# A change to a kernel

A Trainium2 kernel in raw Bass. Each change is traced through the code before it is run; then its result is given, and at the end why.

## The inputs

From the reference program:

~~~python
D_MODEL = 1024
BATCH = 1
SEQ = 1024
DEPTH = 1
CHUNK = 64
POOL_WIDTH = D_MODEL // 2
POOL_WINDOWS = (2, 4, 8, 16)
N_POOL_GROUPS = len(POOL_WINDOWS)
POOL_GROUP = POOL_WIDTH // N_POOL_GROUPS
ATTN_WIDTH = D_MODEL - POOL_WIDTH
HEAD_DIM = 64
N_HEADS = ATTN_WIDTH // HEAD_DIM
Q_BLOCK = 128
IN_WIDTH = POOL_WIDTH + 3 * ATTN_WIDTH + N_HEADS
N_EXPERTS = 32
TOP_K = 4
D_EXPERT = D_MODEL
SWIGLU_LIMIT = 7.0
SWIGLU_ALPHA = 1.702
EXPERT_BLOCK = 128
RMS_EPS = 1e-5
kernel_name = 'hybrid_pool_fox_moe_block'
_drawn_inputs = setup_inputs
def setup_inputs(seed: int = 0) -> dict:
    key = jax.random.key(seed)
    ks = jax.random.split(key, 16)
    f32 = jnp.float32
    L = DEPTH
    def nrm(k, shape, scale):
        return jax.random.normal(k, shape, f32) * scale
    return {
        'x': nrm(ks[0], (BATCH, SEQ, D_MODEL), 1.0),
        'g_mix': 1.0 + nrm(ks[1], (L, D_MODEL), 0.05),
        'w_in': nrm(ks[2], (L, D_MODEL, IN_WIDTH), D_MODEL ** -0.5),
        'b_forget': 2.0 + nrm(ks[3], (L, N_HEADS), 0.5),
        'w_pool': nrm(ks[4], (L, N_POOL_GROUPS, POOL_GROUP, POOL_GROUP), POOL_GROUP ** -0.5),
        'pool_scale': 1.0 + nrm(ks[5], (L, POOL_WIDTH), 0.1),
        'w_out': nrm(ks[6], (L, D_MODEL, D_MODEL), D_MODEL ** -0.5),
        'g_ffn': 1.0 + nrm(ks[7], (L, D_MODEL), 0.05),
        'w_router': nrm(ks[8], (L, D_MODEL, N_EXPERTS), D_MODEL ** -0.5),
        'b_router': nrm(ks[9], (L, N_EXPERTS), 0.01),
        'w_up': nrm(ks[10], (L, N_EXPERTS, D_MODEL, 2 * D_EXPERT), D_MODEL ** -0.5),
        'b_up': nrm(ks[11], (L, N_EXPERTS, 2 * D_EXPERT), 0.01),
        'w_down': nrm(ks[12], (L, N_EXPERTS, D_EXPERT, D_MODEL), D_EXPERT ** -0.5),
        'b_down': nrm(ks[13], (L, N_EXPERTS, D_MODEL), 0.01),
        'g_final': 1.0 + nrm(ks[14], (D_MODEL,), 0.05),
    }
def setup_inputs(seed=0):
    import zlib
    import numpy as np
    out = dict(_drawn_inputs(seed))
    spreads = {}
    factors = {'b_up': 8.0, 'b_down': 8.0}
    for name, (base, spread) in spreads.items():
        noise = np.random.default_rng([zlib.crc32(name.encode()), seed]).standard_normal(out[name].shape)
        drawn = base * np.exp(spread * noise) if base else spread * noise
        out[name] = __import__('jax').numpy.asarray(drawn.astype(out[name].dtype))
    for name, factor in factors.items():
        out[name] = (out[name] * factor).astype(out[name].dtype)
    return out
~~~

## The kernel

This version passes the check below. Parts that the changes do not touch are left out, as marked.

~~~python
from contextlib import ExitStack, nullcontext
import numpy as np
import concourse.bass as bass
from concourse import mybir
F32 = mybir.dt.float32
F32R = mybir.dt.float32r
BF16 = mybir.dt.bfloat16
I32 = mybir.dt.int32
U32 = mybir.dt.uint32
ALU = mybir.AluOpType
ACT = mybir.ActivationFunctionType
AX = mybir.AxisListType
P = 128
D = 1024
S = 1024
KT = D // P
# ... lines 17 to 23 left out
NE = 32
TOPK = 4
EPS = 1e-5
LIMIT = 7.0
ALPHA = 1.702
NEG = -1.0e30
CW = 512
NCH = 6
SLOTS = 160
MAX_ITEMS = 57 + 4
ITEMS = 64
WIDTHS = (128, 136, 152, SLOTS)
# ... lines 36 to 42 left out
    def take(self, name, shape, dt, at=None):
        size = 1
        for n in shape[1:]:
            size *= n
        size *= 2 if dt == BF16 else 4
        off = self.at if at is None else at
        if at is None:
            self.at += (size + 31) // 32 * 32
            assert self.at <= self.end, (name, self.at, self.end)
        return self.nc.alloc_sbuf_tensor_at(name, shape, dt, offset=off)
def build(nc, x, g_mix, w_in, b_forget, w_pool, pool_scale, w_out, g_ffn, w_router, b_router,
          w_up, b_up, w_down, b_down, g_final, ident_in, out):
    ctx = ExitStack()
    with ctx:
        def sem(name):
            return ctx.enter_context(nc.semaphore(name))
# ... lines 59 to 68 left out
        raw = [keep.take(f"weights{i}", [P, KT, CW], F32) for i in range(NCH)]
        raw_r = [keep.take(f"weights{i}_r", [P, KT, CW], F32R, at=raw_at + 4 * KT * CW * i) for i in range(NCH)]
# ... lines 71 to 73 left out
        ident = keep.take("ident", [P, P], F32)
        identb = keep.take("identb", [P, P], BF16)
        one = keep.take("one", [P, 1], F32)
# ... lines 77 to 82 left out
        psum = [ps[:, i * 512:(i + 1) * 512] for i in range(8)]
        psum2 = [ps[:, i * 1024:(i + 1) * 1024] for i in range(4)]
        s_raw = [sem(f"chunk_landed{i}") for i in range(NCH)]
        s_pd = sem("item_chunk_used")
# ... lines 87 to 182 left out
        def quarter(t, q):
            return t[:, 2 * q:2 * q + 2, :]
# ... lines 185 to 196 left out
        with nc.Block() as block:
# ... lines 198 to 291 left out
            def evac(eng, n):
                eng.wait_ge(s_g, n + 1)
                if N_U <= n < N_Q:
                    g, half = divmod(n - N_U, 2)
                    if g >= 2:
                        eng.wait_ge(s_uv, POOL_DONE[g - 2])
                    dst = ubuf[g % 2][:, PAD + half * 512:PAD + half * 512 + 512]
                else:
                    if n >= 4:
                        eng.wait_ge(s_st[n % 4], stored_before(n))
                    dst = stage[n % 4][:]
                if n % 2 == 0:
                    eng.activation(dst, psum[n % 4][:], ACT.Copy).then_inc(s_ge[0], 1)
                else:
                    eng.tensor_copy(dst, psum[n % 4][:]).then_inc(s_ge[1], 1)
# ... lines 307 to 317 left out
            def _(act):
# ... lines 319 to 322 left out
                def squares(i):
# ... lines 324 to 328 left out
                    act.activation(rst[:, i:i + 1], ssq[:, i:i + 1], ACT.Sqrt, bias=epsb[:],
                                   scale=1.0 / D).then_inc(s_sq, 1)
# ... lines 331 to 359 left out
                def pool_out(g):
                    for half in range(2):
# ... lines 362 to 364 left out
                        act.activation(pout[g % 2][:, half * 512:half * 512 + 512], psum[6 + half][:], ACT.Copy,
                                       scale=psc[:, g:g + 1]).then_inc(s_pe, 1)
# ... lines 367 to 385 left out
            def _(dve):
# ... lines 387 to 417 left out
                for half in range(2):
                    dve.wait_ge(s_fa, half + 1)
                    dve.scalar_tensor_tensor(out=fz[:, half * 512:half * 512 + 512], in0=psum[6 + half][0:NH, :], scalar=bfc[:],
                                             in1=fln[:, half * 512:half * 512 + 512], op0=ALU.add, op1=ALU.add).then_inc(s_fv, 1)
                dve.wait_ge(s_fv, 2)
                dve.scalar_tensor_tensor(out=fabs[:], in0=fz[:], scalar=-1.0, in1=fz[:],
                                         op0=ALU.mult, op1=ALU.max).then_inc(s_fv, 1)
                def forget_cumulate():
                    dve.wait_ge(s_fa, 4)
                    dve.scalar_tensor_tensor(out=fabs[:], in0=fz[:], scalar=0.0, in1=fln[:],
                                             op0=ALU.min, op1=ALU.subtract).then_inc(s_fv, 1)
                    dve.wait_ge(s_fv, 4)
                    dve.tensor_scalar(fln[:], fabs[:], -1.0, None, ALU.mult).then_inc(s_fx, 1)
                    dve.wait_ge(s_fx, 1)
                    dve.tensor_tensor_scan(negc[:], fln[:], fln[:], 0.0, ALU.add, ALU.max).then_inc(s_fv, 1)
                dve.wait_ge(s_rc, PAD)
                cnt = 4
                for g in range(NG):
# ... lines 436 to 442 left out
                    for lev in range(g + 1):
# ... lines 444 to 448 left out
                        dve.tensor_tensor(dst[:, PAD:], src[:, PAD:], src[:, PAD - w:PAD + S - w],
                                          ALU.add).then_inc(s_uv, 1)
# ... lines 451 to 454 left out
                    dve.scalar_tensor_tensor(out=other[:, PAD:], in0=src[:, PAD:], scalar=1.0 / w,
                                             in1=u[:, PAD:], op0=ALU.mult, op1=ALU.subtract).then_inc(s_uv, 1)
                    cnt += 1
                    dve.wait_ge(s_uv, cnt)
                    dve.tensor_tensor(src[:, PAD:PAD + w - 1], src[:, PAD:PAD + w - 1], rc[:, 0:w - 1], ALU.mult).then_inc(s_uv, 1)
                    cnt += 1
                    dve.wait_ge(s_uv, cnt)
                    dve.tensor_tensor(other[:, PAD:PAD + w - 1], src[:, PAD:PAD + w - 1],
                                      u[:, PAD:PAD + w - 1], ALU.subtract).then_inc(s_uv, 1)
# ... lines 464 to 468 left out
                for n in range(N_Q, GRP):
# ... lines 470 to 475 left out
                    if n == N_Q + 8:
                        dve.wait_ge(s_nh, 1)
                        dve.tensor_tensor(ncl[:], negc[:], nch[:].bitcast(F32), ALU.subtract).then_inc(s_nl, 1)
# ... lines 479 to 635 left out
        with nc.Block() as block:
            @block.sync
            def _(sp):
# ... lines 639 to 641 left out
                sp.dma_start(gfr[:], g_ffn.to_broadcast([P, D])).then_inc(s_mc, 16)
                for half in range(2):
                    sp.dma_start(raw[4 + half][:], pro_chunks[4 + half]).then_inc(s_wo[half], 16)
# ... lines 645 to 654 left out
            def evac_pt(eng, j, n, parity):
                for tb, k0, blocks in banks(n):
# ... lines 657 to 662 left out
                    if parity == 0:
                        eng.activation(dst, src, ACT.Copy).then_inc(s_E[0], 1)
# ... lines 665 to 667 left out
            def _(act):
                act.sem_inc(s_P[0], P_AHEAD[0])
                act.sem_inc(s_P[1], P_AHEAD[1])
                act.sem_inc(s_E[0], 1)
# ... lines 672 to 677 left out
                def round_y(j, part):
                    act.wait_ge(s_yT[part], j + 1)
                    act.activation(four_tiles(ya_hi, j, part), psum[5 + part][:].rearrange("p (a b t) -> p a b t", a=2, b=2),
                                   ACT.Copy).then_inc(s_yh[part], 1)
                exp(0, 0)
                exp(0, 1)
                with act.Fori(0, NH // 2) as j:
                    for n in range(QT):
# ... lines 686 to 692 left out
                        if n == 5:
                            act.wait_ge(s_mc, 32)
                            act.activation(yp_hi[:, bass.ds(j, 1), :], ypool[:, bass.ds(j, 1), :], ACT.Copy).then_inc(s_oh, 1)
                        if n in (9, 13):
# ... lines 697 to 699 left out
                            act.activation(raw_r[half][:, q, :], raw[4 + half][:, q, :], ACT.Copy).then_inc(s_oh, 1)
                round_y(NH // 2 - 1, INNER)
            @block.vector
            def _(dve):
                dve.sem_inc(s_E[1], 1)
                dve.sem_inc(s_yl[OUTER], 1)
                dve.sem_inc(s_yl[INNER], 1)
                dve.sem_inc(s_Oy, 1)
# ... lines 708 to 715 left out
                def y_rows(j, n):
# ... lines 717 to 719 left out
                    dve.tensor_scalar(ytok[:, qi, h2 * HD:(h2 + 1) * HD], psum[7][:, 0:HD], rrs[:, n:n + 1], None,
                                      ALU.mult).then_inc(s_Oy, 1)
                def rest_y(j, part):
                    dve.wait_ge(s_yh[part], j + 1)
                    dve.tensor_tensor(four_tiles(ya_lo, j, part), psum[5 + part][:].rearrange("p (a b t) -> p a b t", a=2, b=2),
                                      four_tiles(ya_hi, j, part).bitcast(F32), ALU.subtract).then_inc(s_yl[part], 1)
                for n in (0, 1, 2):
                    neg_max(0, n)
                with dve.Fori(0, NH // 2) as j:
                    for n in range(QT):
# ... lines 730 to 743 left out
                        if n == 7:
                            dve.wait_ge(s_oh, 3 * j + 1)
                            dve.tensor_tensor(yp_lo[:, bass.ds(j, 1), :], ypool[:, bass.ds(j, 1), :],
                                              yp_hi[:, bass.ds(j, 1), :].bitcast(F32), ALU.subtract).then_inc(s_ol, 1)
                        if n in (11, 15):
# ... lines 749 to 751 left out
                            dve.tensor_tensor(raw_r[4 + half][:, q, :], raw[4 + half][:, q, :],
                                              raw_r[half][:, q, :].bitcast(F32), ALU.subtract).then_inc(s_ol, 1)
# ... lines 754 to 757 left out
            def _(pe):
                pe.sem_inc(s_T, 6)
                pe.sem_inc(s_O, 4)
# ... lines 761 to 839 left out
        s_dl = sem("disp_landed")
        BIGI = 4096
        DISP_CONSTS = 8 + NFULL + len(WIDTHS)
        xr = [m.take(f"x_res{i}", [P, D], F32) for i in range(2)]
        x2 = [m.take(f"x2_{i}", [P, D], F32) for i in range(4)]
        h2r = [m.take(f"h2_row{i}", [P, D], F32) for i in range(4)]
# ... lines 846 to 854 left out
        sqd = m.take("x2_square_dump", [P, D], BF16)
        rst2 = m.take("x2_rstd", [P, NT], F32)
        gsum = m.take("gate_sum", [P, NT, 2], F32)
        ohe = m.take("one_hot", [P, TOPK, NE], F32)
# ... lines 859 to 864 stand in the diff
        s_x2 = sem("x2_done")
        s_xs = sem("x2_squares")
# ... lines 867 to 877 left out
        s_b0 = sem("b_down_zeroed")
        s_bh = sem("b_down_rounded")
# ... lines 880 to 888 left out
        tbf = m.take("item_base", [P, ITEMS], F32)
        nit = m.take("class_last", [NE, NCLS + 2], I32)
# ... lines 891 to 896 stand in the diff
        gq = m.take("count_over", [NE, NFULL], F32)
        hx = m.take("class_below", [NE, NCLS + 1], F32)
# ... lines 899 to 905 left out
        part = m.take("last_part", [NE, ITEMS], F32)
# ... lines 907 to 913 left out
        xg = m.take("xg", [P, KT, SLOTS], F32)
        gl = m.take("glu", [P, 4, SLOTS], F32)
        sg = m.take("glu_sigmoid", [P, 4, SLOTS], F32)
        ln_ = m.take("lin", [P, 4, SLOTS], F32)
        tm = m.take("glu_lin", [P, 4, SLOTS], F32)
# ... lines 919 to 921 left out
        whi = [m.take(f"w_down_rounded{i}", [P, KT, CW], F32R) for i in range(2)]
        ac = [m.take(f"acc{i}", [P, D], F32, at=raw_at + 4 * D * i) for i in range(NT)]
        uh_at = m.at
        uh = m.take("hidden_r", [P, KT, P], F32R)
# ... lines 926 to 929 left out
        dump = m.take("final_dump", [P, D], BF16, at=rows_at)
        sel = m.take("select", [P, NT, 2 * P], BF16)
        pcol = m.take("position_col", [P, NT], F32)
        selx = m.take("expert_select", [P, P], F32R)
# ... lines 934 to 940 left out
        m.at = yp_at + 4 * 4 * S
        ul_at = m.at
# ... lines 943 to 948 stand in the diff
        s_pc = sem("position_col_done")
        s_sel = sem("select_done")
# ... lines 951 to 955 left out
        s_xe = [sem("xg_even_done"), sem("xg_odd_done")]
        s_gn = sem("gate_next_done")
        s_cur = sem("index_gate_now")
# ... lines 959 to 964 stand in the diff
        s_wb = sem("w_down_rest_done")
        s_rd = sem("rest_products")
        s_uh = sem("hidden_r_done")
        s_ul = sem("hidden_rest_done")
# ... lines 969 to 971 left out
        s_bs = sem("expert_select_done")
# ... lines 973 to 978 left out
        s_fo = sem("final_rows")
        s_fs = sem("final_stored")
# ... lines 981 to 986 stand in the diff
            def last_item(eng):
                return eng.value_load(nit[0:1, NCLS:NCLS + 1], min_val=NCLS - 1, max_val=MAX_ITEMS)
            def by_width(eng, ends, item):
                last_narrow = eng.value_load(nit[0:1, NCLS + 1:], min_val=1, max_val=MAX_ITEMS)
                first = 0
                for w, last, blocks in zip((P, *WIDTHS), (last_narrow, *ends), (1, 2, 2, 2, 2)):
                    with eng.Fori(first, last) as i:
                        item(i, w, blocks)
                    first = last
            def before_last(eng, i, w, n_items):
                return eng.If(i + 1 < n_items) if w == WIDTHS[-1] else nullcontext()
            def x_evac(eng, i, parity, blocks=2):
                for r in range(parity, 4, 2):
                    eng.wait_ge(s_xt, 4 * i + r + 1)
                    for b in range(blocks):
                        dst = xg[:, 2 * r:2 * r + 2, b * P:b * P + BLK[b]]
                        src = psum[4 + r][:, 2 * b * P:2 * (b + 1) * P].rearrange("p (k t) -> p k t", k=2)[:, :, 0:BLK[b]]
                        if parity == 0:
                            last = eng.activation(dst, src, ACT.Copy)
                        else:
                            last = eng.tensor_copy(dst, src)
                    last.then_inc(s_xe[parity], 1)
            @block.sync
            def _(sp):
                for i in range(NT):
# ... lines 1012 to 1014 left out
                    if i == 1:
                        sp.dma_start(wr[:], w_router[0].rearrange("(k p) e -> p k e", p=P)).then_inc(s_mc, 16)
                        sp.dma_start(brr[:], b_router.to_broadcast([P, NE])).then_inc(s_mc, 16)
# ... lines 1018 to 1023 stand in the diff
                e0 = sp.value_load(tab[0:1, 0:1], min_val=0, max_val=NE - 1)
                for c in range(NCH):
                    if c == 1:
                        n_items = sp.value_load(nit[0:1, NCLS - 1:NCLS], min_val=NE, max_val=MAX_ITEMS)
                    sp.dma_start(raw[c][:], item_chunk(e0, c)).then_inc(s_raw[c], 16)
                with sp.Fori(0, n_items - 1) as i:
                    e = sp.value_load(tab[0:1, bass.ds(i + 1, 1)], min_val=0, max_val=NE - 1)
                    for c in range(NCH):
                        sp.wait_ge(s_pd, i * NCH + (c + 1))
                        sp.dma_start(raw[c][:], item_chunk(e, c)).then_inc(s_raw[c], 16)
                sp.wait_ge(s_sd, n_items)
                sp.dma_start(gfin[:], g_final.unsqueeze(0).to_broadcast([P, D])).then_inc(s_gf, 16)
                last = last_item(sp)
                for i in range(NT):
                    if i % 4 == 0:
                        sp.wait_ge(s_pd, last * NCH + (1 + i // 4))
# ... lines 1040 to 1044 left out
            def _(pool):
                pool.iota(ioe[:], pattern=[[1, NE]], base=0, channel_multiplier=0,
# ... lines 1047 to 1053 stand in the diff
                pool.affine_select(out=tri[:], in_=onb[:], pattern=[[1, P]], compare_op=ALU.is_gt, fill=0.0,
                                   base=0, channel_multiplier=-1).then_inc(s_dc, 1)
# ... lines 1056 to 1063 left out
                for q, w in enumerate(WIDTHS[:-1]):
# ... lines 1065 to 1071 left out
                for i in range(NT):
# ... lines 1073 to 1079 left out
                    pool.dma_start(h2g_d[i * P:(i + 1) * P, 0:D], h2r[i % 4][:]).then_inc(s_hs[i % 4], 16)
# ... lines 1081 to 1093 left out
                pool.sem_inc(s_sd, 1)
# ... lines 1095 to 1102 left out
                with pool.Fori(0, n_items - 1) as i:
# ... lines 1104 to 1107 left out
                    for b in range(2):
                        pool.indirect_dma_start(out=acc_d, out_offset=bass.IndirectOffsetOnAxis(ap=ixc[0:BLK[b], b:b + 1], axis=0),
                                                in_=yr[b][0:BLK[b], :], in_offset=None, bounds_check=last_row,
                                                oob_is_err=False, compute_op=ALU.add).then_inc(s_sc, 16)
                    pool.wait_ge(s_sc, i * 32 + 32)
                    pool.sem_inc(s_sd, 1)
                pool.wait_ge(s_cur, n_items + 1)
                pool.wait_ge(s_pd, last * NCH + 3)
# ... lines 1116 to 1128 left out
            def _(act):
                def root(i):
# ... lines 1131 to 1135 left out
                    act.activation(tiny[:, 4:5], tiny[:, 3:4], ACT.Sqrt, bias=epsb[:], scale=1.0 / D).then_inc(s_xs, 1)
                def h2_t(i, b):
# ... lines 1138 to 1140 left out
                    act.activation(h2t[i % 2][:, 4 * b:4 * b + 4, :], psum[4 + b][:].rearrange("p (k t) -> p k t", k=4),
                                   ACT.Copy).then_inc(s_te, 1)
                def h2_rows(i):
                    act.wait_ge(s_xi, i + 1)
                    act.activation(h2r[i % 4][:], h2r[i % 4][:], ACT.Copy, scale=rst2[:, i:i + 1]).then_inc(s_h2, 1)
# ... lines 1146 to 1158 left out
                for i in range(NT):
                    last = act.activation(gall[:, i, :], ex[:, i, :], ACT.Copy, accum_out=gsum[:, i, 0:1])
                last.then_inc(s_ex, 1)
                act.wait_ge(s_gv, 2)
# ... lines 1163 to 1188 stand in the diff
                    act.wait_ge(s_rd, 2 * item + 2)
                    for j in range(4):
                        q = slice(32 * j, 32 * j + 32)
                        last = act.activation(yr[1][0:32, 256 * j:256 * j + 256], psum[1][q, 0:256], ACT.Copy, scale=gc[q, 1:2])
                    return last
                def y_evac(i, w):
# ... lines 1195 to 1198 left out
                    for c in (4, 5):
                        act.wait_ge(s_pd, i * NCH + (c + 1))
                        for q in range(2):
                            last = act.activation(yr[0][:, (c - 4) * 512 + q * 256:(c - 4) * 512 + q * 256 + 256],
                                                  psum[2 * (c % 2)][:, q * 256:q * 256 + 256], ACT.Copy, scale=gc[:, 0:1])
                            if q == 0:
# ... lines 1205 to 1211 stand in the diff
                def row_scale(source, j):
                    if j >= 1:
# ... lines 1214 to 1217 left out
                    act.activation(fs[:, NT + 2 + j:NT + 3 + j], fs[:, j:j + 1], ACT.Sqrt, bias=epsb[:],
                                   scale=1.0 / D).then_inc(s_fa2, 1)
# ... lines 1220 to 1233 left out
            def _(dve):
# ... lines 1235 to 1239 left out
                def residual(i, half):
# ... lines 1241 to 1245 left out
                    dve.tensor_tensor(x2[i % 4][:, c], psum[2 * (i % 2) + half][:], xr[i % 2][:, c], ALU.add).then_inc(s_x2, 1)
                def scaled(i, half):
# ... lines 1248 to 1251 left out
                    dve.tensor_tensor(h2r[i % 4][:, c], x2[i % 4][:, c], gfr[:, c], ALU.mult).then_inc(s_hg, 1)
# ... lines 1253 to 1255 left out
                def choose(i):
# ... lines 1257 to 1259 left out
                    dve.scalar_tensor_tensor(out=lg[:, i, :], in0=psum[6 + i % 2][:, 0:NE], scalar=rst2[:, i:i + 1], in1=brr[:],
                                             op0=ALU.mult, op1=ALU.add).then_inc(s_rv, 1)
# ... lines 1262 to 1271 left out
                    with nc.allow_low_precision(reason="a sum of four values that are 0 or 1, one at most 1"):
                        dve.tensor_reduce(msk[:, i, :], ohe[:].rearrange("p j e -> p e j"), AX.X, ALU.add).then_inc(s_rv, 1)
# ... lines 1274 to 1291 left out
                dve.tensor_tensor(ex[:], lg[:], top8[:, :, 0:1].to_broadcast([P, NT, NE]), ALU.subtract).then_inc(s_gl, 1)
# ... lines 1293 to 1306 left out
                dve.tensor_tensor(ex[:], ex[:], msk[:], ALU.mult).then_inc(s_gv, 1)
# ... lines 1308 to 1332 left out
                dve.tensor_scalar(nit[:, NCLS + 1:], cb[:, 0:1], -1.0, None, ALU.add)
# ... lines 1334 to 1338 left out
                done(dve.scalar_tensor_tensor(out=pm, in0=psum[0][:, 0:NT * NE], scalar=1.0, in1=mk,
                                              op0=ALU.add, op1=ALU.mult))
                dve.tensor_scalar(pm, pm, -1.0, None, ALU.add)
                dve.wait_ge(s_dp, 5)
                done(dve.tensor_copy(tab[:], psum[4][:, 0:ITEMS]))
                done(dve.tensor_scalar(tbf[:], psum[4][:, ITEMS:2 * ITEMS], NOBODY, None, ALU.add))
                dve.sem_inc(s_tb, 1)
                def bias_tables():
                    dve.wait_ge(s_dp, 4)
# ... lines 1348 to 1354 stand in the diff
                dve.sem_inc(s_hf, 1)
                dve.memset(gn[:], 0.0).then_inc(s_gn, 1)
                def position_col(i, blocks):
                    slots = P if blocks == 1 else SLOTS
                    e = dve.value_load(tab[0:1, bass.ds(i, 1)], min_val=0, max_val=NE - 1)
                    dve.wait_ge(s_ip, i + 1)
                    dve.tensor_scalar(pcol[:].unsqueeze(2), posm[:, :, bass.ds(e, 1)], tbf[:, bass.ds(i, 1)], None,
                                      ALU.subtract).then_inc(s_pc, 1)
# ... lines 1363 to 1366 left out
                def index(i, blocks):
                    token = psum[4][:, 0:2 * blocks].rearrange("p (b a) -> p b a", a=2)
                    dve.wait_ge(s_ip, i + 2)
                    dve.tensor_scalar(ixs[:, 0:blocks], token[:, :, 0], float(BIGI), None, ALU.add).then_inc(s_is, 1)
                    dve.wait_ge(s_is, i + 1)
                    dve.tensor_tensor(ixn[:, 0:blocks], ixs[:, 0:blocks], token[:, :, 1], ALU.add).then_inc(s_ix, 1)
                def x_in(i, blocks):
# ... lines 1374 to 1377 left out
                    dve.tensor_copy(gn[:, 0:1], rows[0][:, bass.ds(e + D, 1)]).then_inc(s_gn, 2 // blocks)
                    if blocks == 2:
                        for j in range(4):
                            last = dve.tensor_copy(gn[32 * j:32 * j + 32, 1:2], rows[1][0:32, bass.ds(e + D, 1)])
                        last.then_inc(s_gn, 1)
# ... lines 1383 to 1395 stand in the diff
                    if c in GLU:
                        dve.wait_ge(s_hf, 2 * i + part + 1)
                        for t in range(4):
                            last = dve.tensor_scalar(gl[:, t, 0:w], psum[2 * (c % 2) + t // 2][:, (t % 2) * w:(t % 2 + 1) * w],
                                                     bup[:, 4 * part + t, bass.ds(e, 1)], LIMIT, ALU.add, ALU.min)
                        last.then_inc(s_evd, 1)
                        return
                    for t in range(4):
                        last = dve.tensor_scalar(ln_[:, t, 0:w], psum[2 * (c % 2) + t // 2][:, (t % 2) * w:(t % 2 + 1) * w],
                                                 bup[:, KT + 4 * part + t, bass.ds(e, 1)], LIMIT + 1.0, ALU.add, ALU.min)
                    last.then_inc(s_evd, 1)
                    dve.wait_ge(s_evd, 4 * i + c + 1)
                    dve.scalar_tensor_tensor(out=tm[:, :, 0:w], in0=ln_[:, :, 0:w], scalar=1.0 - LIMIT, in1=gl[:, :, 0:w],
                                             op0=ALU.max, op1=ALU.mult).then_inc(s_tm, 1)
                    dve.wait_ge(s_tm, 2 * i + part + 1)
                    dve.wait_ge(s_sg, 2 * i + part + 1)
                    dve.tensor_tensor(hid[:, 4 * part:4 * part + 4, 0:w], tm[:, :, 0:w], sg[:, :, 0:w],
                                      ALU.mult).then_inc(s_hf, 1)
# ... lines 1414 to 1422 left out
                dve.tensor_copy(gn[:, 0:1], rows[0][:, bass.ds(e + D, 1)]).then_inc(s_gn, 1)
                x_evac(dve, 0, 1, 1)
                dve.wait_ge(s_rw[1], 16)
                dve.wait_ge(s_zy, 2)
                def item(i, w, blocks):
# ... lines 1428 to 1433 stand in the diff
                    dve.wait_ge(s_ye, 4 * i + 1)
                    dve.wait_ge(s_eva, 2 * i + 2)
                    dve.wait_ge(s_gn, 2 * i + 2)
# ... lines 1437 to 1462 stand in the diff
                    dve.wait_ge(s_fa2, 2 * j + 2)
                    dve.reciprocal(fs[:, 2 * NT + 4 + j:2 * NT + 5 + j], fs[:, NT + 2 + j:NT + 3 + j]).then_inc(s_fr, 1)
                    dve.wait_ge(s_fr, j + 1)
                    dve.scalar_tensor_tensor(out=dst, in0=src, scalar=fs[:, 2 * NT + 4 + j:2 * NT + 5 + j],
                                             in1=gfin[:], op0=ALU.mult, op1=ALU.mult).then_inc(s_fo, 1)
# ... lines 1468 to 1474 left out
                dve.tensor_tensor(yr[1][0:BLK[1], :], yr[1][0:BLK[1], :], arow[1][0:BLK[1], :], ALU.add).then_inc(s_fy, 1)
                for half in range(2):
                    dve.wait_ge(s_pd, last * NCH + (half + 5))
                    h = slice(half * 512, half * 512 + 512)
                    dve.scalar_tensor_tensor(out=yr[0][:, h], in0=psum[2 * half][:], scalar=gc[:, 0:1], in1=arow[0][:, h],
                                             op0=ALU.mult, op1=ALU.add).then_inc(s_fy, 1)
# ... lines 1481 to 1483 left out
            def _(pe):
                pe.wait_ge(s_mc, 32)
                def out_proj(i, half, between):
# ... lines 1487 to 1492 left out
                    for k in range(KT):
                        hi = yp_hi[:, k, tok] if k < 4 else ya_hi[:, k - 4, tok]
                        lo = yp_lo[:, k, tok] if k < 4 else ya_lo[:, k - 4, tok]
# ... lines 1496 to 1547 left out
                    last = pe.matmul(o, tri[:], msk[:, i, :], start=(i == 0), stop=True)
                last.then_inc(s_dp, 1)
# ... lines 1550 to 1556 stand in the diff
                pe.wait_ge(s_dv, N_ROW)
                pe.matmul(psum[4][:, 0:2 * ITEMS], onf[0:NE, :], row2[:].rearrange("e a i -> e (a i)"), start=True,
                          stop=True).then_inc(s_dp, 1)
                def index_product(i, blocks):
                    pe.wait_ge(s_sel, i + 1)
                    for b in range(blocks):
# ... lines 1563 to 1566 left out
                def x_rows_ready(i):
                    for b in range(2):
                        pe.wait_ge(s_rw[b], 16 * i + 16)
                    pe.wait_ge(s_ix, i + 1)
                def x_transpose(k, blocks=2):
                    for b in range(blocks):
                        c = (2 * b + k % 2) * P
                        last = pe.transpose(psum[4 + k // 2][:, c:c + P], rows[b][:, k * P:(k + 1) * P], ident[:])
                    if k % 2 == 1:
                        last.then_inc(s_xt, 1)
                def group(i, w, c):
                    if c == 0:
                        pe.wait_ge(s_eva, 2 * i + 1)
                        pe.wait_ge(s_xe[0], 2 * i + 2)
                        pe.wait_ge(s_xe[1], 2 * i + 2)
                    elif c == 1:
                        pe.wait_ge(s_eva, 2 * i + 2)
                    else:
                        pe.wait_ge(s_evd, 4 * i + c - 1)
                    pe.wait_ge(s_raw[c], 16 * i + 16)
                    for t in range(4):
                        o = psum[2 * (c % 2) + t // 2][:, (t % 2) * w:(t % 2 + 1) * w]
                        for k in range(KT):
# ... lines 1590 to 1595 stand in the diff
                        for j in range(4):
                            c, n = 4 + j // 2, 256 * (j % 2)
                            last = pe.matmul(psum[1][32 * j:32 * j + 32, 0:256], hid[:, k, P:], raw[c][:, k, n:n + 256],
                                             start=(k == 0), stop=False)
                    if part == 1:
                        for j in range(4):
# ... lines 1602 to 1636 stand in the diff
                pe.wait_ge(s_tb, 1)
                ends = class_ends(pe)
# ... lines 1639 to 1641 left out
                for k in range(KT):
                    x_transpose(k, 1)
                pe.wait_ge(s_bt, 1)
                def item(i, w, blocks):
                    group(i, w, 0)
                    group(i, w, 1)
# ... lines 1648 to 1653 stand in the diff
                        x_rows_ready(i + 1)
                    else:
                        with pe.If(i + 1 < n_items):
# ... lines 1657 to 1663 stand in the diff
def kernel(**inputs):
    import concourse.bacc as bacc
# ... lines 1666 to 1672 left out
    args.append(nc.dram_tensor("out_0", (1, S, D), F32, kind="ExternalOutput").ap())
# ... lines 1674 to 1676 left out
~~~

## The check

Each version is built for the chip and then run in the instruction-level simulator with its race detector on. The run must end, and the outputs must be finite and agree with the reference within bounds. A version can fail by a data race, a semaphore race, a deadlock, NaN or inf, wrong values, a read of memory that it has not written, or a refusal by the build. The simulator fills memory that was never written with NaN and refuses most reads of bytes that still belong to an earlier tile.

## Change 1, to the kernel above

~~~diff
--- before.py
+++ after.py
@@ -859,6 +859,7 @@
         gall = m.take("gates_dense", [P, NT, NE], F32)
         bdn = m2.take("b_down_sb", [P, D], F32)
         ioe = m.take("iota_e", [P, NE], F32)
+        bu2 = m.take("b_up_second_part", [P, D], F32)
         s_io = sem("iota_e_set")
         s_xr = [sem(f"x_res_landed{i}") for i in range(2)]
         s_og = sem("out_proj_done")
@@ -891,6 +892,7 @@
         bup = m.take("b_up_t", [P, 2 * KT, NE], F32)
         bdn_at = m.at
         bdn_r = m.take("b_down_split", [P, D], F32R)
+        bur = m.take("b_up_split", [P, D], F32R)
         pme = m.take("expert_rows", [P, NE], F32)
         moe_at = m.at
         sm = m.take("small", [NE, 8], F32)
@@ -943,6 +945,8 @@
         ul = m.take("hidden_rest", [P, KT, P], F32R)
         arow = [m.take(f"acc_rows{b}", [P, D], F32, at=raw_at + 4 * (KT * CW * 2 + D * b)) for b in range(2)]
         yr = [m.take(f"y_rows{b}", [P, D], F32) for b in range(2)]
+        xl = m.take("xg_rest", [P, KT, P], F32R)
+        xh = m.take("xg_rounded", [P, KT, P], F32R)
         BLK = (P, SLOTS - P)
         s_z = sem("rows_select_zeroed")
         s_zy = sem("y_zeroed")
@@ -959,6 +963,9 @@
         s_evd = sem("up_evacuated")
         s_eva = sem("down_evacuated")
         s_sg = sem("sigmoid_done")
+        s_xh = sem("xg_rounded_done")
+        s_xl = sem("xg_rest_done")
+        s_ht = sem("hidden_transposed")
         s_tm = sem("glu_lin_done")
         s_hf = sem("hidden_done")
         s_wa = sem("w_down_rounded")
@@ -981,6 +988,9 @@
         s_po = sem("last_rows_stored")
         s_gf = sem("g_final_landed")
         GLU = (0, 2)
+        def as_rows(t):
+            return t[:].rearrange("p a s -> p (a s)")[:, 0:CW]
+        gl_rows, sg_rows, ln_rows, tm_rows = as_rows(gl), as_rows(sg), as_rows(ln_), as_rows(tm)
         with nc.Block() as block:
             def class_ends(eng):
                 return [eng.value_load(nit[0:1, c:c + 1], min_val=c + 2, max_val=MAX_ITEMS) for c in range(NCLS)]
@@ -1018,6 +1028,8 @@
                         sp.dma_start(bul[:], b_up[0]).then_inc(s_dl, 16)
                         for r in range(2):
                             sp.dma_start(bdn[r * NE:(r + 1) * NE, :], b_down[0]).then_inc(s_dl, 16)
+                            sp.dma_start(bu2[r * NE:(r + 1) * NE, 0:CW], b_up[0, :, CW:D]).then_inc(s_dl, 16)
+                            sp.dma_start(bu2[r * NE:(r + 1) * NE, CW:], b_up[0, :, D + CW:]).then_inc(s_dl, 16)
                 sp.wait_ge(s_ex, 3)
                 sp.dma_start(h2g_d.rearrange("(i p) r -> p i r", p=P)[:, :, D:ROW], gall[:]).then_inc(s_gs, 16)
                 sp.wait_ge(s_tb, 1)
@@ -1047,7 +1059,8 @@
                           allow_small_or_imprecise_dtypes=True).then_inc(s_io, 1)
                 pool.wait_ge(s_io, 1)
                 pool.memset(bdn[2 * NE:, :], 0.0).then_inc(s_b0, 1)
-                pool.wait_ge(s_b0, 1)
+                pool.memset(bu2[2 * NE:, :], 0.0).then_inc(s_b0, 1)
+                pool.wait_ge(s_b0, 2)
                 pool.memset(onf[:], 1.0).then_inc(s_dc, 1)
                 pool.memset(onb[:], 1.0).then_inc(s_dc, 1)
                 pool.wait_ge(s_dc, 2)
@@ -1163,26 +1176,48 @@
                 for i in range(NT):
                     last = act.activation(gall[:, i, :], ex[:, i, :], ACT.Copy, scale=gsum[:, i, 1:2])
                 last.then_inc(s_ex, 1)
-                act.wait_ge(s_b0, 1)
-                act.wait_ge(s_dl, 48)
+                act.wait_ge(s_b0, 2)
+                act.wait_ge(s_dl, 112)
                 act.wait_ge(s_og, 2 * NT)
                 act.activation(bdn_r[:], bdn[:], ACT.Copy).then_inc(s_bh, 1)
+                act.activation(bur[:, 0:CW], bu2[:, 0:CW], ACT.Copy).then_inc(s_bh, 1)
+                act.activation(bur[:, CW:], bu2[:, CW:], ACT.Identity, bias=one[:]).then_inc(s_bh, 1)
                 act.sem_inc(s_eva, 2)
                 act.sem_inc(s_ye, 1)
                 act.wait_ge(s_tb, 1)
                 ends = class_ends(act)
                 n_items = ends[-1]
-                def round_weights(i, c):
+                def round_weights(i, c, quarters=range(4)):
                     act.wait_ge(s_raw[c], 16 * i + 16)
-                    for q in range(4):
-                        act.activation(quarter(whi[c - 4], q), quarter(raw[c], q), ACT.Copy).then_inc(s_wa, 1)
+                    for q in quarters:
+                        act.activation(quarter(whi[c % 2], q), quarter(raw[c], q), ACT.Copy).then_inc(s_wa, 1)
                 def round_hidden(i, part):
                     act.wait_ge(s_hf, 2 * i + part + 2)
                     act.activation(uh[:, 4 * part:4 * part + 4, :], hid[:, 4 * part:4 * part + 4, 0:P], ACT.Copy).then_inc(s_uh, 1)
-                def sigmoids(i, w):
-                    for part, c in enumerate(GLU):
-                        act.wait_ge(s_evd, 4 * i + c + 1)
-                        act.activation(sg[:, :, 0:w], gl[:, :, 0:w], ACT.Sigmoid, scale=ALPHA).then_inc(s_sg, 1)
+                def sigmoid(i, part, w):
+                    act.wait_ge(s_evd, 4 * i + GLU[part] + 1)
+                    act.activation(sg[:, :, 0:w], gl[:, :, 0:w], ACT.Sigmoid, scale=ALPHA).then_inc(s_sg, 1)
+                def narrow_item(i):
+                    act.wait_ge(s_xe[0], 2 * i + 2)
+                    act.wait_ge(s_xe[1], 2 * i + 2)
+                    act.activation(xh[:], xg[:, :, 0:P], ACT.Copy).then_inc(s_xh, 1)
+                    round_weights(i, 2)
+                    sigmoid(i, 0, P)
+                    round_weights(i, 3)
+                    round_hidden(i, 0)
+                    act.wait_ge(s_evd, 4 * i + 3)
+                    act.activation(sg_rows, gl_rows, ACT.Sigmoid, scale=ALPHA).then_inc(s_sg, 1)
+                    act.wait_ge(s_pd, NCH * i + 3)
+                    round_weights(i, 4)
+                    act.wait_ge(s_pd, NCH * i + 4)
+                    round_weights(i, 5, range(2))
+                    act.wait_ge(s_ht, i + 1)
+                    act.activation(uh[:, 4:, :], psum[1][:].rearrange("p (k t) -> p k t", k=4), ACT.Copy).then_inc(s_uh, 1)
+                    round_weights(i, 5, range(2, 4))
+                def wide_item(i, w):
+                    act.sem_inc(s_wa, 8)
+                    for part in range(2):
+                        sigmoid(i, part, w)
                         round_weights(i, 4 + part)
                         round_hidden(i, part)
                 def y_rest(item):
@@ -1205,7 +1240,10 @@
                                 last.then_inc(s_ye, 2)
                         last.then_inc(s_eva, 1)
                 def item(i, w, blocks):
-                    sigmoids(i, w)
+                    if w == P:
+                        narrow_item(i)
+                    else:
+                        wide_item(i, w)
                     with before_last(act, i, w, n_items):
                         x_evac(act, i + 1, 0, blocks)
                         y_evac(i, w)
@@ -1348,7 +1386,10 @@
                     dve.tensor_copy(bup[:, 0:KT, :], psum[2][:, 0:KT * NE].rearrange("p (t e) -> p t e", t=KT))
                     dve.tensor_scalar(bup[:, KT:, :], psum[2][:, KT * NE:].rearrange("p (t e) -> p t e", t=KT), 1.0, None, ALU.add)
                     dve.tensor_tensor(pme[:], ident[:, 0:NE], ident[:, NE:2 * NE], ALU.add)
-                    dve.wait_ge(s_bh, 1)
+                    dve.wait_ge(s_bh, 3)
+                    dve.tensor_tensor(bur[NE:2 * NE, 0:CW], bu2[NE:2 * NE, 0:CW], bur[NE:2 * NE, 0:CW].bitcast(F32), ALU.subtract)
+                    dve.scalar_tensor_tensor(out=bur[NE:2 * NE, CW:], in0=bu2[NE:2 * NE, CW:], scalar=1.0,
+                                             in1=bur[NE:2 * NE, CW:].bitcast(F32), op0=ALU.add, op1=ALU.subtract)
                     done(dve.tensor_tensor(bdn_r[NE:2 * NE, :], bdn[NE:2 * NE, :], bdn_r[NE:2 * NE, :].bitcast(F32), ALU.subtract))
                     dve.sem_inc(s_bt, 1)
                 dve.sem_inc(s_cur, 1)
@@ -1383,13 +1424,31 @@
                     x_evac(dve, i, 1, blocks)
                 def weight_rest(i, c, quarters):
                     for q in quarters:
-                        dve.wait_ge(s_wa, 8 * i + 4 * (c - 4) + q + 1)
-                        dve.tensor_tensor(quarter(raw_r[c], q), quarter(raw[c], q), quarter(whi[c - 4], q).bitcast(F32),
+                        dve.wait_ge(s_wa, 16 * i + 4 * (c - 2) + q + 1)
+                        dve.tensor_tensor(quarter(raw_r[c], q), quarter(raw[c], q), quarter(whi[c % 2], q).bitcast(F32),
                                           ALU.subtract).then_inc(s_wb, 1)
                 def hidden_rest(i, part):
                     dve.wait_ge(s_uh, 2 * i + part + 1)
                     h = slice(4 * part, 4 * part + 4)
                     dve.tensor_tensor(ul[:, h, :], hid[:, h, 0:P], uh[:, h, :].bitcast(F32), ALU.subtract).then_inc(s_ul, 1)
+                def second_part_rows(i):
+                    dve.wait_ge(s_pd, i * NCH + 3)
+                    dve.wait_ge(s_hf, 2 * i + 2)
+                    dve.tensor_scalar(gl_rows, psum[0][:], LIMIT, None, ALU.min).then_inc(s_evd, 1)
+                    weight_rest(i, 4, range(4))
+                    dve.wait_ge(s_pd, i * NCH + 4)
+                    dve.tensor_scalar(ln_rows, psum[2][:], LIMIT + 1.0, None, ALU.min).then_inc(s_evd, 1)
+                    dve.wait_ge(s_evd, 4 * i + 4)
+                    dve.scalar_tensor_tensor(out=tm_rows, in0=ln_rows, scalar=1.0 - LIMIT, in1=gl_rows,
+                                             op0=ALU.max, op1=ALU.mult).then_inc(s_tm, 1)
+                    dve.wait_ge(s_tm, 2 * i + 2)
+                    dve.wait_ge(s_sg, 2 * i + 2)
+                    dve.tensor_tensor(ln_rows, tm_rows, sg_rows, ALU.mult).then_inc(s_hf, 1)
+                    weight_rest(i, 5, range(2))
+                    dve.wait_ge(s_uh, 2 * i + 2)
+                    dve.tensor_tensor(ul[:, 4:, :], psum[1][:].rearrange("p (k t) -> p k t", k=4), uh[:, 4:, :].bitcast(F32),
+                                      ALU.subtract).then_inc(s_ul, 1)
+                    weight_rest(i, 5, range(2, 4))
                 def evac(i, w, c, e):
                     dve.wait_ge(s_pd, i * NCH + (c + 1))
                     part = c // 2
@@ -1428,6 +1487,12 @@
                     e = dve.value_load(tab[0:1, bass.ds(i, 1)], min_val=0, max_val=NE - 1)
                     with before_last(dve, i, w, n_items):
                         position_col(i + 1, blocks)
+                    if w == P:
+                        dve.wait_ge(s_xh, i + 1)
+                        dve.tensor_tensor(xl[:], xg[:, :, 0:P], xh[:].bitcast(F32), ALU.subtract).then_inc(s_xl, 1)
+                        weight_rest(i, 2, range(3))
+                    else:
+                        dve.sem_inc(s_wb, 8)
                     evac(i, w, 0, e)
                     dve.tensor_copy(selx[:], pme[:, bass.ds(e, 1)].to_broadcast([P, P])).then_inc(s_bs, 1)
                     dve.wait_ge(s_sd, i + 1)
@@ -1437,26 +1502,24 @@
                     dve.wait_ge(s_ix, i + 1)
                     dve.tensor_copy(ixc[:], ixn[:])
                     dve.tensor_copy(gc[:], gn[:]).then_inc(s_cur, 1)
+                    if w == P:
+                        weight_rest(i, 2, range(3, 4))
+                        weight_rest(i, 3, range(4))
                     with before_last(dve, i, w, n_items):
                         index(i + 1, blocks)
-                    for c in range(1, 4):
-                        evac(i, w, c, e)
-                        if c == 1:
-                            if w == P:
-                                weight_rest(i, 4, range(4))
-                            hidden_rest(i, 0)
-                        elif c == 2:
-                            if w == P:
-                                weight_rest(i, 5, range(4))
-                        elif w == P:
-                            hidden_rest(i, 1)
-                        else:
-                            for part in range(2):
-                                dve.wait_ge(s_rd, 2 * i + part + 1)
-                                for down in (4, 5):
-                                    weight_rest(i, down, range(2 * part, 2 * part + 2))
-                                if part == 0:
-                                    hidden_rest(i, 1)
+                    evac(i, w, 1, e)
+                    hidden_rest(i, 0)
+                    if w == P:
+                        second_part_rows(i)
+                    else:
+                        evac(i, w, 2, e)
+                        evac(i, w, 3, e)
+                        for part in range(2):
+                            dve.wait_ge(s_rd, 2 * i + part + 1)
+                            for down in (4, 5):
+                                weight_rest(i, down, range(2 * part, 2 * part + 2))
+                            if part == 0:
+                                hidden_rest(i, 1)
                     with before_last(dve, i, w, n_items):
                         x_in(i + 1, blocks)
                 def scaled_rows(dst, src, j):
@@ -1550,7 +1613,7 @@
                 pe.wait_ge(s_dv, N_CLS)
                 pe.matmul(psum[3][0:NE, 0:NCLS], trif[0:NE, 0:NE], cc[:], start=True, stop=True)
                 pe.matmul(psum[3][0:NE, NCLS:2 * NCLS], onf[0:NE, 0:NE], cc[:], start=True, stop=True).then_inc(s_dp, 1)
-                pe.wait_ge(s_dl, 48)
+                pe.wait_ge(s_dl, 112)
                 for t in range(2 * KT):
                     last = pe.transpose(psum[2][:, t * NE:(t + 1) * NE], bul[:, t * P:(t + 1) * P], ident[0:NE, 0:NE])
                 last.then_inc(s_dp, 1)
@@ -1590,6 +1653,43 @@
                             last = pe.matmul(o, raw[c][:, k, t * P:(t + 1) * P], xg[:, k, 0:w],
                                              start=(k == 0), stop=(k == KT - 1))
                     last.then_inc(s_pd, 1)
+                def row_group(i, c):
+                    o, lo = psum[2 * (c % 2)][:], raw_r[c]
+                    pe.wait_ge(s_evd, 4 * i + c - 1)
+                    if c == 2:
+                        pe.wait_ge(s_xl, i + 1)
+                        pe.wait_ge(s_bs, i + 1)
+                    for k in range(KT):
+                        if k % 2 == 0:
+                            pe.wait_ge(s_wb, 16 * i + 4 * (c - 2) + k // 2 + 1)
+                        pe.matmul(o, xh[:, k, :], whi[c % 2][:, k, :], start=(k == 0), stop=False)
+                        pe.matmul(o, xh[:, k, :], lo[:, k, :], start=False, stop=False)
+                        pe.matmul(o, xl[:, k, :], whi[c % 2][:, k, :], start=False, stop=False)
+                    pe.matmul(o, selx[:], bur[:, (c - 2) * CW:(c - 1) * CW], start=False, stop=True).then_inc(s_pd, 1)
+                def narrow_down(i, blocks):
+                    for part in range(2):
+                        for c in (4, 5):
+                            o, lo = psum[2 * (c % 2)][:], raw_r[c]
+                            if part == 0:
+                                pe.wait_ge(s_evd, 4 * i + c - 1)
+                            if c == 4:
+                                pe.wait_ge(s_ul, 2 * i + part + 1)
+                            for k in range(4 * part, 4 * part + 4):
+                                if part == 0:
+                                    x_transpose(k + 4 * (c - 4), blocks)
+                                if k % 2 == 0:
+                                    pe.wait_ge(s_wb, 16 * i + 4 * (c - 2) + k // 2 + 1)
+                                pe.matmul(o, uh[:, k, :], whi[c % 2][:, k, :], start=(k == 0), stop=False)
+                                pe.matmul(o, uh[:, k, :], lo[:, k, :], start=False, stop=False)
+                                pe.matmul(o, ul[:, k, :], whi[c % 2][:, k, :], start=False, stop=False)
+                            if part == 0 and c == 4:
+                                pe.wait_ge(s_hf, 2 * i + 3)
+                                for j in range(4):
+                                    last = pe.transpose(psum[1][:, j * P:(j + 1) * P], ln_rows[:, j * P:(j + 1) * P], ident[:])
+                                last.then_inc(s_ht, 1)
+                            if part == 1:
+                                pe.matmul(o, selx[:], bdn_r[:, (c - 4) * CW:(c - 3) * CW], start=False, stop=True).then_inc(s_pd, 1)
+                    pe.sem_inc(s_rd, 2)
                 def rest_product(i, part):
                     pe.wait_ge(s_hf, 2 * i + part + 2)
                     for k in range(4 * part, 4 * part + 4):
@@ -1602,35 +1702,32 @@
                             last = pe.matmul(psum[1][32 * j:32 * j + 32, 0:256], selx[:, 0:32].bitcast(F32),
                                              bdn_r[:, 256 * j:256 * j + 256].bitcast(F32), start=False, stop=True)
                     last.then_inc(s_rd, 1)
-                def split_down(i, w, blocks, x_next):
+                def wide_down(i, blocks, x_next):
                     for c in (4, 5):
                         pe.wait_ge(s_raw[c], 16 * i + 16)
                     pe.wait_ge(s_bs, i + 1)
                     for part in range(2):
-                        if w > P:
-                            if part == 0:
-                                pe.wait_ge(s_evd, 4 * i + 3)
-                            rest_product(i, part)
+                        if part == 0:
+                            pe.wait_ge(s_evd, 4 * i + 3)
+                        rest_product(i, part)
                         pe.wait_ge(s_ul, 2 * i + part + 1)
                         for c in (4, 5):
                             if part == 0:
                                 pe.wait_ge(s_evd, 4 * i + c - 1)
                             for k in range(4 * part, 4 * part + 4):
                                 if k % 2 == 0:
-                                    pe.wait_ge(s_wa, 8 * i + 4 * (c - 4) + k // 2 + 1)
+                                    pe.wait_ge(s_wa, 16 * i + 4 * (c - 2) + k // 2 + 1)
                                 if part == 0 and x_next:
                                     x_transpose(k + 4 * (c - 4), blocks)
-                                pe.matmul(psum[2 * (c % 2)][:], uh[:, k, :], whi[c - 4][:, k, :], start=(k == 0), stop=False)
-                                pe.matmul(psum[2 * (c % 2)][:], ul[:, k, :], whi[c - 4][:, k, :], start=False, stop=False)
-                    for c, part in ((4, 0), (5, 0), (4, 1), (5, 1)) if w > P else ((4, 0), (4, 1), (5, 0), (5, 1)):
+                                pe.matmul(psum[2 * (c % 2)][:], uh[:, k, :], whi[c % 2][:, k, :], start=(k == 0), stop=False)
+                                pe.matmul(psum[2 * (c % 2)][:], ul[:, k, :], whi[c % 2][:, k, :], start=False, stop=False)
+                    for c, part in ((4, 0), (5, 0), (4, 1), (5, 1)):
                         o = psum[2 * (c % 2)][:]
-                        pe.wait_ge(s_wb, 8 * i + (4 * part + 2 * (c - 3) if w > P else 4 * (c - 3)))
+                        pe.wait_ge(s_wb, 16 * i + 8 + 4 * part + 2 * (c - 3))
                         for k in range(4 * part, 4 * part + 4):
                             pe.matmul(o, uh[:, k, :], raw_r[c][:, k, :], start=False, stop=False)
                         if part == 1:
                             pe.matmul(o, selx[:], bdn_r[:, (c - 4) * CW:(c - 3) * CW], start=False, stop=True).then_inc(s_pd, 1)
-                    if w == P:
-                        pe.sem_inc(s_rd, 2)
                 pe.sem_inc(s_ip, 1)
                 pe.wait_ge(s_z, 3)
                 index_product(0, 1)
@@ -1648,6 +1745,12 @@
                     with before_last(pe, i, w, n_items):
                         pe.wait_ge(s_ye, 4 * i + 1)
                         index_product(i + 1, blocks)
+                    if w == P:
+                        row_group(i, 2)
+                        row_group(i, 3)
+                        x_rows_ready(i + 1)
+                        narrow_down(i, blocks)
+                        return
                     group(i, w, 2)
                     group(i, w, 3)
                     if w < WIDTHS[-1]:
@@ -1657,7 +1760,7 @@
                             x_rows_ready(i + 1)
                             for k in range(KT):
                                 x_transpose(k)
-                    split_down(i, w, blocks, w < WIDTHS[-1])
+                    wide_down(i, blocks, w < WIDTHS[-1])
                 by_width(pe, ends, item)
 _INS = ["x", "g_mix", "w_in", "b_forget", "w_pool", "pool_scale", "w_out", "g_ffn", "w_router", "b_router",
         "w_up", "b_up", "w_down", "b_down", "g_final"]
~~~

### Trace

1. The hunks, in order.
   - Allocation: `bu2` and `bur` (4 KiB per partition each) in `m`; `xl` and `xh` (4 KiB each) after `yr`; semaphores `s_xh`, `s_xl`, `s_ht`; row views of `gl`, `sg`, `ln_`, `tm`.
   - sync: four more DMAs on `s_dl`, into `bu2`.
   - gpsimd: one more memset on `s_b0`.
   - scalar: three increments of `s_bh`; `narrow_item` and `wide_item`; `s_wa` now counts 16 per item.
   - vector: `bur` rest, `weight_rest` renumbered, `second_part_rows`, a rewritten `item`; `s_wb` counts 16.
   - tensor: `s_dl` 112, `row_group`, `narrow_down`, `wide_down`; banks 0, 1, 2 and 4 to 7.

2. Bias table: is `s_dl` right? `bul` gives 16 and two `bdn` copies give 32, which is the old 48. Four `bu2` copies add 64, so 112 matches both printed waits. Partitions 0 to 63 of `bu2` come from DMA, and 64 to 127 from `pool.memset(bu2[2 * NE:, :], 0.0)`, covered by `s_b0` 2. The scalar engine waits for both before reading all 128 partitions.

3. Bias values. `bur[:, CW:]` is b+1 rounded, from `ACT.Identity, bias=one[:]`, so partitions 64 to 127 hold 1, not 0. Does that leak? `pme` is `ident[:, 0:NE]` plus `ident[:, NE:2 * NE]`, non-zero only on partitions e and e+32, so `selx` multiplies those rows by 0. The rest rows are (b+1) minus the rounded value, on partitions 32 to 63 for both inputs, so both start in one quadrant. Vector waits `s_bh` 3, the count of the three activations. Chunk 2 takes `b_up` columns 512 to 1023 and chunk 3 takes 1536 to 2047, matching `bup[:, 4 * part + t` and `KT + 4 * part + t`. Closed.

4. Space. Growth is 4 KiB for `bu2`, 4 KiB for `bur` and 8 KiB after `yr`; `m.end` and the regions are left out, so no total can be formed. Bytes from `yp_at + 4 * 4 * S` on may have held out-projection operands. `xh` is first written after `act.wait_ge(s_og, 2 * NT)`, and `xl` after `s_xh`, so those readers are ordered first. What else lies there is in omitted lines.

5. Counts for a narrow item. `s_wa`: 4 (c=2) + 4 (c=3) + 4 (c=4) + 2 + 2 (c=5) = 16. `s_wb`: 3+1, 4, 4, 2+2 = 16. A wide item adds 8 by `sem_inc` and 8 by rounding or rests. With i=0, c=5, q=3 the wait is 16. With i=1, c=2, q=0 it is 17. `s_evd` gets evac 0, evac 1, `gl_rows`, `ln_rows` = 4. `s_hf` starts at 1 and gains 2, `s_sg` 2, `s_tm` 2, `s_uh` 2, `s_ul` 2. All agree with the waits.

6. Reuse of `whi`. For c=4 the scalar engine overwrites `whi[0]` after `act.wait_ge(s_pd, NCH * i + 3)`, which is `row_group(i, 2)` finished. That group needed all four `s_wb` of c=2, so vector's reads are finished too. `whi[1]` follows with `NCH * i + 4`. For the next item's c=2, `y_evac(i, w)` has waited for `s_pd` 6i+6. Closed.

7. `xg`, `xh`, `xl`. Scalar reads `xg` after both `s_xe` reach 2i+2. Vector waits `s_xh`, so its odd-row rewrite of `xg` comes after that read. Scalar's even rewrite comes after `s_evd` 4i+1, which vector issues after `xl`, and the Trainium skill's page "VectorE: DVE Perf Modes" has the next op not start until the pipe empties unless it is unheld. Is `xl` then proven complete before scalar rewrites? The tensor engine waits `s_xl` before chunk 2, and scalar waits `s_pd` 6i+3 before its evacuation. That closes it without relying on queue order.

8. The row-wise second half. `gl_rows` is written after `s_hf` 2i+2, whose multiply needed `s_sg` and `s_tm` of part 0; `gl`, `sg` and `tm` are then free. `ln_rows` is written over after `s_tm` 2i+2, the op that read it. `as_rows` covers 512 contiguous of 640 elements, so the four 128-column transposes are in range. The next item's writer of `ln_` waits for `s_pd`, after the transposes.

9. Bank 1. Could the transposes collide with readers? Chunk 0's evacuation of banks 0 and 1 is proven by `s_evd` 4i+1. Scalar reads bank 1 after `s_ht`, vector after `s_uh` 2i+2, and the tensor engine waits `s_ul` 2i+2 in part 1 before going on to the next item. The two readers are serial; matmuls meanwhile write banks 0 and 2 and x transposes write 4 to 7. `first_mm` of a transpose clears bank 1 only, by the skill's page "PSUM — Partial Sum Buffer". Closed.

10. Deadlock, i=0. Scalar: `xh`, rounds c=2, waits `s_evd` 1. Vector: `xl`, three rests of c=2, evac 0, then the fourth rest and c=3, which needs scalar's c=3 rounding after the sigmoid that evac 0 released. Tensor: groups 0 and 1, `index_product(1)`, `row_group(2)`. `index(1)` on vector waits for that product, issued before any row group. Then `row_group(3)`, c=4 part 0 (`s_wb` 9, 10), transposes on `s_hf` 3, c=5 part 0 (`s_wb` 13, 14). Vector reaches 14 before waiting for `s_uh` 2, which needs only `s_ht`. Quarters 15 and 16 follow `s_ht`, and are wanted only in part 1. No cycle. `s_raw` waits dropped on the tensor engine are replaced through `s_wa` and `s_wb`.

11. x transposes run unconditionally in `narrow_down`. Is there always an i+1? `before_last` guards only `WIDTHS[-1]`, and `class_ends` gives each class end a minimum of c+2, so a narrow item is printed as never last. `x_rows_ready(i + 1)` waits `s_ix` i+2, so bank 4's index is read first.

12. `dve.sem_inc(s_wb, 8)` in a wide item: can it satisfy the previous item's wait for 16i? The page on PSUM warns that a sequencer increment may fire before engine work completes. `position_col` sits between for all but the last item, its later lines omitted. For the last item only `x_in` copies stand between. The previous tensor wait for `s_wb` 16i could be met early if the increment overtakes the last rest. What `sem_inc` emits is not printed, so this stays a possible semaphore race. Scalar's `sem_inc(s_wa, 8)` is safe: `y_evac` waited for `s_pd` 6i.

13. Wide path. `wide_down` waits `s_wb` 16i + 8 + 4·part + 2(c−3): 10, 12, 14, 16, matching vector's order of c=4 then 5 by pairs. Operands of the new matmuls are all F32R written by scalar or vector; outputs are 512 columns, one bank. The clamps `LIMIT`, `LIMIT + 1.0` and `1.0 - LIMIT` act on values whose bias is already summed.

14. Weighing. No certain fault appears. The possible ones are the vector `sem_inc` of step 12 (only if it overtakes queued engine work) and space in the omitted regions. The riskiest new access is the overwrite of `whi[0]` for c=4, closed by `act.wait_ge(s_pd, NCH * i + 3)`. The forecast is that the version passes.

Verdict before the run: it passes the check (chance of passing: 71 in 100).

### Result

The version failed with a semaphore race.

~~~text
SemaphoreRace: DVE (I-5633) increments semaphore 237:w_down_rest_done from 496 to 504 and is not ordered after PE (I-7924)'s wait for it >= 494, which can be met by DVE (I-5524) (incremented it to 493), DVE (I-5528) (incremented it to 494) and also by this update: on hardware the wait may pass after either.
~~~

## Trying a fix

Step 12 found it. The update from 496 to 504 is `dve.sem_inc(s_wb, 8)` of item 31. The wait for 494 is `wide_down`'s of item 30 (480 + 8 + 4 + 2). The repair must put that update after `evac(i, w, 0, e)`'s wait on `s_pd`.

~~~diff
--- before.py
+++ after.py
@@ -1492,7 +1492,7 @@
                         dve.tensor_tensor(xl[:], xg[:, :, 0:P], xh[:].bitcast(F32), ALU.subtract).then_inc(s_xl, 1)
                         weight_rest(i, 2, range(3))
-                    else:
+                    evac(i, w, 0, e)
+                    if w > P:
                         dve.sem_inc(s_wb, 8)
-                    evac(i, w, 0, e)
                     dve.tensor_copy(selx[:], pme[:, bass.ds(e, 1)].to_broadcast([P, P])).then_inc(s_bs, 1)
                     dve.wait_ge(s_sd, i + 1)
~~~

The evacuation of chunk 0 waits for `s_pd` 6i+1, which the tensor engine raises only after all its `s_wb` waits of item i-1, narrow or wide. The update is therefore ordered after them. It still precedes the wide rests, so the counts stay 16 per item, and group 0 needs no `s_wb`, so no cycle arises. The remaining risk is a different fault that the first one hid, such as one in left-out lines. Chance of passing: 87 in 100.

The patched version passed the check.

The pass bears out that an order after the tensor engine's earlier waits is enough; the patched version was not run on a chip. The patch cures the fault and keeps the count of 16 and the whole change. The "must" in the try is too strong: an added `dve.wait_ge(s_pd, NCH * i)` before the update would give that order too. By the rule below, an added `dve.wait_ge(s_wb, 16 * i)` before it would also do, since it orders the update after the increments that the earlier waits counted.

## Why change 1 failed

The rule is a settled point about waits for at least a count: an increment that the wait did not count is safe when it is ordered after the wait, or after the increments that the wait counted. No printed line gave the checker either order.

In the kernel before the change, `s_wb` had no bulk increment; a wide item's first increment of it followed that item's own `s_rd`.

Harm on a chip is unclear: the counted rests come earlier in vector's program, and the skill's PSUM page lets sequencer increments run ahead of engine work, but the end of `position_col` is left out.

The trace in hindsight. Step 12 named the right instruction and a semaphore race, but asked only whether the increment "overtakes the last rest". It did not look for an order after the tensor engine's waits, which would also have made the increment safe. It also leaned on `position_col` for most items. The printed wait there, `dve.wait_ge(s_ip, i + 1)`, is met by an index product issued before the previous item's down products, so it orders nothing after their `s_wb` waits.

Step 13 listed the waits 10, 12, 14 and 16 without looking for a later acknowledgement from the tensor engine to vector. In a wide item the x transposes precede those waits, so `x_in` gives none, while `evac`'s `s_pd` wait came one line too late. Step 14 then ranked this below a pass.

Step 11 inferred from the class ends' minima that a narrow item is never last, but a minimum of c+2 does not make one end exceed the one before. The printed support is that the kernel before the change, which passed, already ran `x_rows_ready(i + 1)` unguarded for every `w < WIDTHS[-1]`. Step 12's clearance of `s_wa` stands: `y_evac` waits on `s_pd`, and the patched version passed with `act.sem_inc(s_wa, 8)` where it was.

To carry over. When a bulk increment is added to keep a per-item count in step, check that it is ordered after the consumer's earlier waits on that semaphore or after the increments that those waits counted. One way is a wait on something the consumer signals after its last earlier wait, here `s_pd` of the item's first group.
